# A change to a kernel

A Trainium2 kernel in raw Bass. Each change is traced through the code before it is run; then its result is given, and at the end why.

## The inputs

From the reference program:

~~~python
D_MODEL = 1024
BATCH = 1
SEQ = 512
DEPTH = 2
DEC_BATCH = 8
DEC_SEQ = 1
PAST_LEN = 4096
PAGE_SIZE = 128
N_EVEN = (DEPTH + 1) // 2
N_ODD = DEPTH // 2
GLA_HEADS = 4
GLA_DK = D_MODEL // 16
GLA_DV = D_MODEL // 8
GLA_K_WIDTH = GLA_HEADS * GLA_DK
GLA_V_WIDTH = GLA_HEADS * GLA_DV
GATE_RANK = 16
GATE_NORMALIZER = 16.0
POOL_WINDOWS = (2, 4, 8, 16)
POOL_GROUPS = len(POOL_WINDOWS)
POOL_WIDTH = D_MODEL // 2
POOL_GROUP_WIDTH = POOL_WIDTH // POOL_GROUPS
POOL_BUF = max(POOL_WINDOWS) - 1
EVEN_IN = 2 * GLA_K_WIDTH + 2 * GLA_V_WIDTH + GATE_RANK + POOL_WIDTH
RET_HEADS = 4
RET_DK = D_MODEL // RET_HEADS
RET_DV = 2 * RET_DK
RET_QK_WIDTH = RET_HEADS * RET_DK
RET_V_WIDTH = RET_HEADS * RET_DV
ODD_IN = 2 * RET_QK_WIDTH + 2 * RET_V_WIDTH
ROPE_BASE = 10000.0
D_FF = -(-8 * D_MODEL // (3 * 256)) * 256
CHUNK = 64
EPS = 1e-6
kernel_name = "hybrid_gla_pool_retnet_step"
_drawn_inputs = setup_inputs
def setup_inputs(seed: int = 0) -> dict:
    key = jax.random.key(seed)
    ks = jax.random.split(key, 24)
    f32 = jnp.float32
    def nrm(k, shape, scale):
        return jax.random.normal(k, shape, f32) * scale
    return {
        "x_prompt": nrm(ks[0], (BATCH, SEQ, D_MODEL), 1.0),
        "x_sample": nrm(ks[1], (DEC_BATCH, DEC_SEQ, D_MODEL), 1.0),
        "state_gla": nrm(ks[2], (N_EVEN, DEC_BATCH, GLA_HEADS, GLA_DK, GLA_DV), 0.5),
        "state_pool": nrm(ks[3], (N_EVEN, DEC_BATCH, POOL_BUF, POOL_WIDTH), 1.0),
        "state_ret": nrm(ks[4], (N_ODD, DEC_BATCH, RET_HEADS, RET_DK, RET_DV), 1.0),
        "norm_mix": 1.0 + nrm(ks[5], (DEPTH, D_MODEL), 0.02),
        "norm_ffn": 1.0 + nrm(ks[6], (DEPTH, D_MODEL), 0.02),
        "norm_final": 1.0 + nrm(ks[7], (D_MODEL,), 0.02),
        "w_in_even": nrm(ks[8], (N_EVEN, D_MODEL, EVEN_IN), D_MODEL ** -0.5),
        "w_gate_b": nrm(ks[9], (N_EVEN, GATE_RANK, GLA_K_WIDTH), GATE_RANK ** -0.5),
        "b_gate": nrm(ks[10], (N_EVEN, GLA_K_WIDTH), 0.1),
        "gla_gain": 1.0 + nrm(ks[11], (N_EVEN, GLA_DV), 0.02),
        "pool_w": nrm(ks[12], (N_EVEN, POOL_GROUPS, POOL_GROUP_WIDTH, POOL_GROUP_WIDTH),
                       POOL_GROUP_WIDTH ** -0.5),
        "pool_scale": 1.0 + nrm(ks[13], (N_EVEN, POOL_WIDTH), 0.02),
        "w_out_even": nrm(ks[14], (N_EVEN, GLA_V_WIDTH + POOL_WIDTH, D_MODEL),
                          (GLA_V_WIDTH + POOL_WIDTH) ** -0.5),
        "w_in_odd": nrm(ks[15], (N_ODD, D_MODEL, ODD_IN), D_MODEL ** -0.5),
        "w_out_odd": nrm(ks[16], (N_ODD, RET_V_WIDTH, D_MODEL), RET_V_WIDTH ** -0.5),
        "w_ffn_gate": nrm(ks[17], (DEPTH, D_MODEL, D_FF), D_MODEL ** -0.5),
        "w_ffn_up": nrm(ks[18], (DEPTH, D_MODEL, D_FF), D_MODEL ** -0.5),
        "w_ffn_down": nrm(ks[19], (DEPTH, D_FF, D_MODEL), D_FF ** -0.5),
    }
def setup_inputs(seed=0):
    import zlib
    import numpy as np
    out = dict(_drawn_inputs(seed))
    spreads = {}
    factors = {'norm_ffn': 2.875, 'norm_final': 2.864, 'gla_gain': 5.311, 'pool_scale': 3.709}
    for name, (base, spread) in spreads.items():
        noise = np.random.default_rng([zlib.crc32(name.encode()), seed]).standard_normal(out[name].shape)
        drawn = base * np.exp(spread * noise) if base else spread * noise
        out[name] = __import__('jax').numpy.asarray(drawn.astype(out[name].dtype))
    for name, factor in factors.items():
        out[name] = (out[name] * factor).astype(out[name].dtype)
    return out
~~~

## The kernel

This version passes the check below. Parts that the changes do not touch are left out, as marked.

~~~python
from contextlib import ExitStack
import numpy as np
import concourse.bass as bass
from concourse import mybir
F32 = mybir.dt.float32
F32R = mybir.dt.float32r
ACT = mybir.ActivationFunctionType
ALU = mybir.AluOpType
ds = bass.ds
P = 128
DM, KT = 1024, 8
NP_, NS, T = 512, 8, 520
# ... lines 13 to 19 left out
HEADS = 4
# ... lines 21 to 48 left out
def build(nc, io):
# ... lines 50 to 60 left out
    x = fixed("x", [P, KT, T], F32)
    h = [fixed("h_hi", [P, KT, T], F32R), fixed("h_lo", [P, KT, T], F32R)]
# ... lines 63 to 91 left out
    op_hi, o = region("op_hi", [P, KT, T], F32R, op_off)
    gsil, _ = region("gsil", [P, 4, T], F32, o)
    op_lo, end = region("op_lo", [P, KT, T], F32R, o)
    pbuf, o = region("pbuf", [P, 4, NS, 15], F32, op_off)
    wa_raw, o2 = region("wa_raw", [P, KT * P], F32, o)
    evs, _ = region("evs", [NS, 512], F32, o)
    wa_hi, o = region("wa_hi", [P, KT * P], F32R, o2)
    wa_lo, o = region("wa_lo", [P, KT * P], F32R, o)
# ... lines 100 to 140 left out
    with ExitStack() as ctx:
# ... lines 142 to 214 left out
        def _(sp):
# ... lines 216 to 243 left out
            sp.wait_ge(s_hhi, 3 * KT)
            sp.wait_ge(s_hlo, 3 * KT)
            sp.wait_ge(s_acc, 3 * KT)
# ... lines 247 to 264 left out
            sp.wait_ge(s_yst, 16 * KT)
# ... lines 266 to 270 left out
        def _(act):
# ... lines 272 to 291 left out
            for m in range(KT):
# ... lines 293 to 369 left out
            def ffn(l):
# ... lines 371 to 389 left out
                def down(m, size):
                    if size:
                        hi(d0 + 2 * m + 2, 0, size, (s_half, KT * l + m + 1))
# ... lines 393 to 396 left out
                with act.Fori(0, KT - 1) as m:
                    down(m, W_DOWN)
                down(KT - 1, W_FULL if l == 0 else 0)
# ... lines 400 to 406 left out
            def finish_rows(hp):
                act.wait_ge(r_sg, 4 * hp + 4)
                act.wait_ge(r_os, 8 * hp + 8)
                act.activation(t2[0:NS, 0:512], ax[3][0:NS, :], ACT.Copy).then_inc(r_osr, 1)
            def finish_turned(hp):
                act.wait_ge(r_ot, hp + 1)
                settled()
                act.activation(o32[:, ds(4 * hp, 4), NP_:T], ax[3][:, 0:32].rearrange("p (d b) -> p d b", d=4),
                               ACT.Copy).then_inc(r_osc, 1)
            def finish_root(hp):
                act.wait_ge(r_ms, hp + 1)
                act.activation(rt[:, 0:5], ax[3][:, 64:69], ACT.Sqrt, bias=eps[:, 0:1], scale=2.0).then_inc(r_rt, 1)
            def finish_copy(hp):
                act.wait_ge(r_bc, hp + 1)
                act.activation(rs[:, 0:NP_], ax[2][:], ACT.Copy)
                act.activation(rs[:, NP_:T], ax[3][:, 72:72 + NS], ACT.Copy).then_inc(r_rc, 1)
            def decay(hh, b):
                n = 8 * hh + b
                act.wait_ge(r_in[b % 4], 16 * (2 * hh + b // 4 + 1))
                settled()
                act.activation(sring[:, b % 4].rearrange("p t n -> p (t n)"), sring[:, b % 4].rearrange("p t n -> p (t n)"),
                               ACT.Copy, scale=vec[:, ds(V_GM + hh, 1)]).then_inc(r_g, 1)
            def q_first(hh, b):
                act.wait_ge(r_sn, 8 * hh + b + 1)
                act.activation(qbuf[b % 2][:, 0:512], sring[:, b % 4, 0, :], ACT.Copy, scale=qs[:, 0, b:b + 1]).then_inc(r_ta, 1)
            def sum_hi(hh, b):
                want(act, r_os, 8 * hh + b)
                act.wait_ge(r_qs, 8 * hh + b + 1)
                act.activation(th[:], qbuf[b % 2][:, 0:512], ACT.Copy).then_inc(r_th, 1)
            def head(hh):
                m0 = M_OI + 12 * hh
                first = isinstance(hh, int) and hh == 0
                def chunk(n):
                    hi(C_OI + 6 * hh + n + 2, n % 2, W_FULL, (s_mm, m0 + 2 * n + 2))
# ... lines 441 to 451 stand in the diff
                    finish_root(hh - 1)
                for b in range(BLK):
                    act.wait_ge(r_tr, 7 * hh + b + 1)
                    act.activation(vtok[:, b, :], ax[b % 2][:], ACT.Copy).then_inc(r_vh, 1)
                    if b == 1:
                        chunk(2)
                    if b == 0 and not first:
                        finish_copy(hh - 1)
                chunk(3)
                act.wait_ge(r_tr, 7 * hh + 5)
                if first:
                    act.wait_ge(r_z, 1)
                act.activation(vs[0:NS, :], ax[3][0:NS, :], ACT.Copy).then_inc(r_vsc, 1)
                def prob_hi(j):
                    act.wait_ge(r_p, 4 * hh + j + 1)
                    a, b = PROB_AT[j], PROB_AT[j + 1]
                    act.activation(prob[:, a:b], prob_raw[:, a:b], ACT.Copy).then_inc(r_ph, 1)
                decay(hh, 0)
                decay(hh, 1)
                def silu(q):
                    act.wait_ge(s_out, m0 + 8 + q + 1)
                    if not first:
# ... lines 474 to 489 stand in the diff
                    settled()
                    for b in range(2):
# ... lines 492 to 504 stand in the diff
                    act.activation(o32[:, ds(4 * hh + q, 1), 0:NP_].rearrange("p a n -> p (a n)"), ax[q % 2][:],
                                   ACT.Copy).then_inc(r_pvc, 1)
                def state(q):
                    act.wait_ge(r_st, 2 * hh + q + 1)
# ... lines 509 to 529 stand in the diff
            def out_hi(n):
# ... lines 531 to 548 stand in the diff
            finish_copy(HEADS - 1)
            for q in range(4):
                act.wait_ge(r_on, 4 * (HEADS - 1) + q + 1)
                out_hi(12 + q)
            with act.Fori(0, N_OO // 2) as i:
                for j in range(2):
                    n = 2 * i + j
                    h_hi(3, n, (s_out, M_OO + n + 1))
                    hi(C_OO + n + 2, j, W_FULL, (s_mm, M_OO + n + 1))
            ffn(1)
            act.activation(t1[:, 0:8], eps[:], ACT.Sqrt)
            for m in Y_POOL:
                act.wait_ge(s_acc, 8 * 4 + m + 1)
                act.activation(x[:, m, :], x[:, m, :], ACT.Copy, scale=gain(4, m)).then_inc(s_xg, 1)
            act.wait_ge(s_ms, 5)
            act.activation(rt[:, 0:2], ax[3][:, 64:66], ACT.Sqrt, bias=eps[:, 0:1]).then_inc(s_rt, 1)
            act.wait_ge(s_bc, 5)
            act.activation(rstd[:, 0:2 * P], ax[2][:, 0:2 * P], ACT.Copy).then_inc(s_rstd, 1)
            act.wait_ge(s_ms, 6)
            act.activation(rt[:, 2:5], ax[0][:, 66:69], ACT.Sqrt, bias=eps[:, 0:1]).then_inc(s_rt, 1)
            act.wait_ge(s_bc, 6)
            act.activation(rstd[:, 2 * P:NP_], ax[1][:, 2 * P:NP_], ACT.Copy)
            act.activation(rstd[:, NP_:T], ax[0][:, 72:72 + NS], ACT.Copy).then_inc(s_rstd, 1)
        @block.vector
        def _(dve):
# ... lines 574 to 591 left out
            for m in range(KT):
# ... lines 593 to 599 left out
            for m, t in ((KT - 2, t2), (KT - 1, t3)):
# ... lines 601 to 776 left out
            def ffn(l):
# ... lines 778 to 813 left out
                with dve.Fori(0, KT // 2 - 1) as i:
                    for j in range(2):
                        down(2 * i + j, (dm + j) % 2, W_DOWN)
                down(KT - 2, dm % 2, W_DOWN)
                if l == 0:
                    down(KT - 1, (dm + 1) % 2, W_FULL)
# ... lines 820 to 823 left out
            def finish_gate(hp, q):
                o = flat(o32, 4 * hp + q)
                dve.wait_ge(r_acc, 5 * hp + 5)
                dve.wait_ge(r_sg, 4 * hp + q + 1)
                dve.tensor_tensor(o, o, flat(rg, q), ALU.mult).then_inc(r_gd, 1)
            def finish_norm(hp, q):
                o = flat(o32, 4 * hp + q)
                dve.wait_ge(r_rc, hp + 1)
                dve.wait_ge(r_gd, 4 * hp + q + 1)
                dve.tensor_tensor(o, o, rs[:], ALU.mult).then_inc(r_on, 1)
            def new_state(hh, b):
                dve.wait_ge(r_vb, 8 * hh + b + 1)
                dve.wait_ge(r_g, 8 * hh + b + 1)
                dve.wait_ge(r_ks, hh + 1)
                for t in range(2):
                    a = dve.scalar_tensor_tensor(out=sring[:, b % 4, t, :], in0=ax[2][:], scalar=ks[:, t, b:b + 1],
                                                 in1=sring[:, b % 4, t, :], op0=ALU.mult, op1=ALU.add)
                a.then_inc(r_sn, 1)
            def q_sum(hh, b):
                dve.wait_ge(r_ta, 8 * hh + b + 1)
                buf = qbuf[b % 2][:, 0:512]
                dve.scalar_tensor_tensor(out=buf, in0=sring[:, b % 4, 1, :], scalar=qs[:, 1, b:b + 1], in1=buf,
                                         op0=ALU.mult, op1=ALU.add).then_inc(r_qs, 1)
            def sum_lo(hh, b):
                want(dve, r_os, 8 * hh + b)
                dve.wait_ge(r_th, 8 * hh + b + 1)
                dve.tensor_tensor(tl[:], qbuf[b % 2][:, 0:512], th[:].bitcast(F32), ALU.subtract).then_inc(r_tl, 1)
            def head(hh):
                m0 = M_OI + 12 * hh
                first = isinstance(hh, int) and hh == 0
                def chunk(n):
                    lo(C_OI + 6 * hh + n + 2, n % 2, W_FULL)
                if first:
                    invert(2)
                    dve.wait_ge(s_rstd, 3)
# ... lines 859 to 866 stand in the diff
                    taken(m0 + t, (M_OI + t) % 2, halves(rv, t))
                    if t == 0 and not first:
                        sum_lo(hh - 1, 7)
                    if t == 1:
                        chunk(0)
                    if t == 3:
                        chunk(1)
                dve.wait_ge(r_csr, 2)
                if first:
                    dve.wait_ge(s_xs, 16)
                if not first:
                    finish_invert(hh - 1)
                def v_lo(b):
                    dve.wait_ge(r_vh, 4 * hh + b + 1)
                    dve.tensor_tensor(vtok_lo[:, b, :], ax[b % 2][:], vtok[:, b, :].bitcast(F32), ALU.subtract).then_inc(r_trc, 1)
                def rope(t, dst, k):
                    want(dve, r_rot, 4 * hh + 2 * k)
                    want(dve, r_sg, 4 * hh)
                    for u in range(2):
                        dve.wait_ge(s_mm, m0 + t + u + 1)
                        src = ps[(M_OI + t + u) % 2][:, :, 0:HT]
                        dve.tensor_tensor(two(tmp[u]), src, halves(cs, 0), ALU.mult)
                        dve.tensor_tensor(two(tmp[2 + u]), src, halves(cs, 1), ALU.mult).then_inc(s_out, 1)
# ... lines 890 to 895 stand in the diff
                    dve.tensor_tensor(dst[:, 0, :], t0[:], t3[:], ALU.subtract).then_inc(r_rot, 1)
                    dve.tensor_tensor(dst[:, 1, :], t1[:], t2[:], ALU.add).then_inc(r_rot, 1)
                rope(4, rq, 0)
                v_lo(2)
                v_lo(3)
                chunk(2)
                if not first:
                    dve.wait_ge(r_sto, 16 * hh)
                rope(6, rk, 1)
                chunk(3)
                dve.wait_ge(r_rot, 4 * hh + 4)
                dve.tensor_copy(qs[:], rq[:, :, NP_:T])
                dve.tensor_scalar(ks[:], rk[:, :, NP_:T], 1.0 / 16, None, ALU.mult).then_inc(r_ks, 1)
                dve.wait_ge(r_vsc, hh + 1)
# ... lines 910 to 919 stand in the diff
                    dve.wait_ge(r_sc, 4 * hh + j + 1)
                    dve.wait_ge(r_d, 16 * (hh + 1))
                    n = NP_ - P * j
                    dve.tensor_tensor(prob_raw[:, PROB_AT[j]:PROB_AT[j + 1]], ax[j % 2][:, 0:n], dec[:, 0:n],
                                      ALU.mult).then_inc(r_p, 1)
                def probs_lo(j):
                    dve.wait_ge(r_ph, 4 * hh + j + 1)
                    a, b = PROB_AT[j], PROB_AT[j + 1]
                    dve.tensor_tensor(prob_lo[:, a:b], prob_raw[:, a:b], prob[:, a:b].bitcast(F32),
                                      ALU.subtract).then_inc(r_pl, 1)
                def k_lo(q):
                    dve.wait_ge(r_kh, 2 * hh + q + 1)
                    for b in range(2):
                        i = 2 * q + b
                        a = dve.scalar_tensor_tensor(out=ktok_lo[:, i, :], in0=ax[q][:, 256 * b:256 * b + 256],
                                                     scalar=vec[:, ds(V_KS + 4 * hh + i, 1)],
                                                     in1=ktok[:, i, :].bitcast(F32), op0=ALU.mult, op1=ALU.subtract)
                    a.then_inc(r_ktc, 1)
                g_tile(0)
                probs(0)
                probs(1)
                new_state(hh, 0)
                q_sum(hh, 0)
                probs_lo(0)
                probs_lo(1)
                def sequence(b):
# ... lines 946 to 972 stand in the diff
            def out_lo(n):
                k = OO_ORDER[n]
# ... lines 975 to 989 stand in the diff
                finish_norm(HEADS - 1, q)
                out_lo(11 + q)
            out_lo(15)
            with dve.Fori(0, N_OO // 2) as i:
                for j in range(2):
                    n = 2 * i + j
                    dve.wait_ge(s_xl, 16)
                    residual(M_OO + n, (M_OO + j) % 2, n)
                    h_lo(3, n)
                    lo(C_OO + n + 2, j, W_FULL)
            ffn(1)
            def last_squares(part, c0, c1):
                dve.wait_ge(*((s_half, 2 * KT), (s_mm, M_D[1] + KT))[part])
                dve.tensor_tensor(x[:, KT - 1, c0:c1], ps[(M_D[1] + KT - 1) % 2][:, part, 0:HT], x[:, KT - 1, c0:c1],
                                  ALU.add).then_inc(s_x7, 1)
                dve.wait_ge(s_x7, part + 1)
                dve.wait_ge(s_acc, 8 * 4 + 7)
                dve.tensor_tensor(sq[:, c0:c1], x[:, KT - 1, c0:c1], x[:, KT - 1, c0:c1], ALU.mult).then_inc(s_sql, 1)
            for part, (a, b, blocks) in enumerate(Y_PARTS):
                last_squares(part, HT * part, HT * part + HT)
                dve.wait_ge(s_rt, 5 + part)
                dve.reciprocal(rr[:, blocks[0]:blocks[-1] + 1], rt[:, blocks[0]:blocks[-1] + 1]).then_inc(s_rr, 1)
                dve.wait_ge(s_rstd, 5 + part)
# ... lines 1013 to 1016 left out
        def _(pool):
            pool.memset(eps[:], EPS).then_inc(s_eps, 1)
            pool.memset(qmask[:], 0.0).then_inc(s_qz, 1)
            def squares(n, m, ready):
# ... lines 1021 to 1025 left out
                elif n == 0 and m >= KT - 2:
                    pool.wait_ge(s_acc, m)
                    pool.wait_ge(s_sq0, m - (KT - 2) + 1)
# ... lines 1029 to 1034 left out
            for m in range(KT):
# ... lines 1036 to 1057 left out
            for n, m0 in ((1, M_EO), (2, M_D[0])):
                for m in range(KT):
# ... lines 1060 to 1076 left out
                pool.wait_ge(r_acc, 5 * hp + 4)
                pool.wait_ge(r_osc, hp + 1)
                src = o32[:, ds(4 * hp, 4), NP_:T]
                pool.tensor_tensor(t1[:, 0:4 * NS].rearrange("p (d b) -> p d b", d=4), src, src, ALU.mult).then_inc(r_sq, 1)
                pool.wait_ge(r_sq, 5 * hp + 4)
                pool.tensor_tensor(t1[:, 4 * NS:6 * NS], t1[:, 0:2 * NS], t1[:, 2 * NS:4 * NS], ALU.add).then_inc(r_sq, 1)
                pool.wait_ge(r_sq, 5 * hp + 5)
                pool.tensor_tensor(t0[:, NP_:T], t1[:, 4 * NS:5 * NS], t1[:, 5 * NS:6 * NS], ALU.add).then_inc(r_acc, 1)
            def head(hh, last=False):
                first = isinstance(hh, int) and hh == 0
                if not first:
                    squares_decode(hh - 1)
                for b in range(NS):
                    pool.wait_ge(r_sn, 8 * hh + b + 1)
                    pool.sem_inc(s_pstep, 1)
                    pool.dma_start(io["ret_s"][ds(4 * b + hh, 1)].rearrange("a p n -> p (a n)"),
                                   sring[:, b % 4, :, :].rearrange("p t n -> p (t n)")).then_inc(r_so[b % 4], 16)
                    if b + 3 < NS or not last:
                        if b or not first:
                            pool.wait_ge(r_so[(b + 3) % 4], 16 * (2 * hh + (b + 3) // 4))
                            pool.wait_ge(r_qs, 8 * hh + b)
                            pool.sem_inc(s_pstep, 1)
                        dec_load(hh + (b + 3) // NS, (b + 3) % NS)
                    if b == 1 and not last:
# ... lines 1101 to 1107 stand in the diff
                pool.dma_start(io["ret_p"][ds(hh, 1)].rearrange("a p n -> p (a n)"),
                               rst[:].rearrange("p t n -> p (t n)")).then_inc(r_sto, 16)
            pool.wait_ge(s_mm, M_OI)
            pool.memset(vs[:].bitcast(F32), 0.0).then_inc(r_z, 1)
            pool.dma_start(dec[:], io["dec"][0]).then_inc(r_d, 16)
            for b in range(3):
                dec_load(0, b)
            pool.wait_ge(s_ms, 3)
            head(0)
            with pool.Fori(1, HEADS - 1) as hh:
                head(hh)
            head(HEADS - 1, last=True)
            squares_decode(HEADS - 1)
            pool.wait_ge(r_ms, 4)
            for n, m0 in ((3, M_OO), (4, M_D[1])):
                for m in range(KT if n == 3 else KT - 1):
                    squares(n, m, (s_out, m0 + m + 1))
            pool.wait_ge(s_xg, len(Y_POOL))
            for part, (a, b, _) in enumerate(Y_PARTS):
                pool.wait_ge(s_rstd, 5 + part)
                for m in Y_POOL:
                    pool.tensor_tensor(x[:, m, a:b], x[:, m, a:b], rstd[:, a:b], ALU.mult).then_inc(s_yp, 1)
        @block.tensor
        def _(pe):
            def product(m, par, ks_, lhs, rhs, first, last, before=None, after=None, count=True, banks=None, free=None):
# ... lines 1133 to 1135 left out
                for n, (kw, kx) in enumerate(ks_):
                    if before:
                        before(kx)
                    for q, (a, b) in enumerate(((0, 0), (0, 1), (1, 0))):
                        for t in range(2):
                            ins = pe.matmul(dst[t], lhs(a, kw), rhs[b][:, kx, HT * t:HT * t + HT],
                                            start=(first and n == 0 and q == 0), stop=(last and n == len(ks_) - 1 and q == 2))
                    if after:
                        after(n)
                if count:
                    ins.then_inc(s_mm if last else s_half, 1)
# ... lines 1147 to 1150 left out
            KS = [(k, k) for k in range(KT)]
# ... lines 1152 to 1174 left out
            def h_ready(n):
                return lambda k: pe.wait_ge(s_hlo, 8 * n + k + 1)
            def wa(a, k):
                return (wa_hi, wa_lo)[a][:, k * P:k * P + P]
            def e_tile(name):
                m = E_AT[name]
                if name == "a":
                    product(m, m % 2, KS, wa, h, True, True, before=h_ready(0), banks=[ax[t][:, 0:HT] for t in range(2)])
# ... lines 1183 to 1203 left out
                else:
                    i = E_TILES.index(name)
                    c = i // 2
                    before = None
                    if name == "q0":
                        before = lambda k: pe.wait_ge(*((s_wlo0, 1) if k < KT // 2 else (s_wlo, 1)))
                    else:
                        pe.wait_ge(s_wlo, c + 1)
                    after = {"q1": lambda k: {NORM_0_AFTER[0]: norm_sum, NORM_0_AFTER[1]: norm_spread}
                                   .get(k, lambda n: None)(0),
                             "g2": lambda k: gla_sum() if k == GLA_SUM_AFTER else None,
                             "g3": lambda k: gla_spread(GLA_SPREAD_AFTER.index(k)) if k in GLA_SPREAD_AFTER else None}\
                        .get(name)
                    product(m, m % 2, KS, weights(c % 2, P * (i % 2), 256), h, True, True, before=before,
                            after=after, free={"q1": 0, "k0": 1}.get(name))
# ... lines 1219 to 1324 left out
            def eo_part(n, j, ks_, before=None):
                m = M_EO + 2 * n + j
                product(m, m % 2, [(k, k) for k in ks_], weights(n % 2, P * j, 256), (op_hi, op_lo), ks_[0] == 4,
                        ks_[-1] == 3, before=before, count=ks_[-1] == 3)
# ... lines 1329 to 1332 left out
            for j in range(2):
                eo_part(0, j, EO_HEADS, before=(lambda k: pe.wait_ge(s_oplo, k + 5)) if j == 0 else None)
# ... lines 1335 to 1338 left out
            def norm_inside(n):
                def after(k):
                    if k == 4:
                        norm_sum(n)
                    if k == KT - 1:
                        norm_spread(n)
                return after
            def ffn(l):
                c0, m0, d0, dm = C_F[l], M_F[l], C_D[l], M_D[l]
                def pair(i, first=False):
                    for j in range(2):
                        n = 2 * i + j
                        pe.wait_ge(s_wlo, c0 + n + 1)
                        for u in range(2):
                            start = first and j == 0 and u == 0
                            product(m0 + 2 * n + u, (m0 + u) % 2, KS, weights(j, P * u, 256), h, True, True,
                                    before=h_ready(1 + 2 * l) if start else None,
                                    after=norm_inside(1 + 2 * l) if start else None)
# ... lines 1357 to 1362 left out
                def down(m, u, check=False):
                    for half in range(2):
                        pe.wait_ge(s_wlo, d0 + 2 * m + half + 1)
                        product(dm + m, (dm + u) % 2, [(k, 11 * half + k) for k in range(11)], weights(half, 0, P),
                                (hid_hi, hid_lo), half == 0, half == 1, before=hid_ready if check else None)
                with pe.Fori(0, KT // 2 - l) as i:
                    for u in range(2):
                        down(2 * i + u, u, check=u == 0)
                if l == 1:
                    down(KT - 2, 0)
            ffn(0)
            def dec_out(hh, b):
                if b == 0:
                    pe.wait_ge(r_vl, hh + 1)
                    if isinstance(hh, int) and hh == 0:
                        pe.wait_ge(r_sel, 3)
                pe.wait_ge(r_tl, 8 * hh + b + 1)
                for part in (th, tl):
                    ins = pe.matmul(ax[3][:], osel[:, NS - 1 - b:NS - 1 - b + P], part[:], start=(b == 0 and part is th),
                                    stop=(b == NS - 1 and part is tl))
                ins.then_inc(r_os, 1)
            def turn_out(hp):
                pe.wait_ge(r_osr, hp + 1)
                pe.sem_inc(s_tstep, 1)
                for d in range(4):
                    ins = pe.transpose(ax[3][:, NS * d:NS * d + NS], t2[0:NS, P * d:P * d + P], ident[0:NS, 0:NS])
                ins.then_inc(r_ot, 1)
            def finish_sum(hp):
                pe.wait_ge(r_acc, 5 * hp + 5)
                mean_square(t0, 64, r_ms)
            def finish_spread(hp):
                pe.wait_ge(r_rr, hp + 1)
                spread(2, 72, 0, r_bc)
# ... lines 1396 to 1407 stand in the diff
                            pe.wait_ge(r_stc, 2 * hh - 1 + b)
                    else:
                        pe.wait_ge(r_trc, 4 * hh + b - 1)
                    pe.wait_ge(s_out, m0 + 4)
                    for q in range(4):
                        ins = pe.transpose(ax[b % 2][:, P * q:P * q + P], rv[:, q, P * b:P * b + P], ident[:])
                    ins.then_inc(r_tr, 1)
                def turn_vs():
                    if not first:
                        pe.wait_ge(r_rc, hh)
                    for q in range(4):
                        ins = pe.transpose(ax[3][0:NS, P * q:P * q + P], rv[:, q, NP_:T], ident[:])
                    ins.then_inc(r_tr, 1)
                def scores(j):
                    pe.wait_ge(r_rot, 4 * hh + 4)
                    pe.wait_ge(*((r_trc, 4 * hh + 3 + j) if j < 2 else (r_p, 4 * hh + j - 1)))
                    for t in range(2):
                        ins = pe.matmul(ax[j % 2][:, 0:NP_ - P * j], rk[:, t, P * j:P * j + P], rq[:, t, P * j:NP_],
                                        start=(t == 0), stop=(t == 1))
                    ins.then_inc(r_sc, 1)
                def turn_k(q):
                    pe.wait_ge(r_p, 4 * hh + 3 + q)
                    for b in range(2):
# ... lines 1431 to 1434 left out
                def pv(q):
                    pe.wait_ge(*((r_ktc, 2 * hh + q + 1) if q < 2 else (r_pvc, 4 * hh + q - 1)))
                    if q == 0:
                        pe.wait_ge(r_pl, 4 * hh + 4)
                    for j in range(BLK):
                        for n, (v, p_) in enumerate(((vtok, prob), (vtok_lo, prob), (vtok, prob_lo))):
                            ins = pe.matmul(ax[q % 2][:, P * j:NP_], v[:, j, P * q:P * q + P],
                                            p_[:, PROB_AT[j]:PROB_AT[j + 1]], start=(j == 0 and n == 0),
                                            stop=(j == BLK - 1 and n == 2))
                    ins.then_inc(r_pv, 1)
                def state(q):
                    pe.wait_ge(r_pvc, 4 * hh + 3 + q)
                    for j in range(BLK):
                        for n, (k, v) in enumerate(((ktok, vtok), (ktok_lo, vtok), (ktok, vtok_lo))):
                            ins = pe.matmul(ax[q][:], k[:, j, P * q:P * q + P], v[:, j, :], start=(j == 0 and n == 0),
                                            stop=(j == BLK - 1 and n == 2))
                    ins.then_inc(r_st, 1)
                def spread_v(b):
                    want(pe, r_sn, 8 * hh + b)
                    if b == 0:
                        pe.wait_ge(r_vl, hh + 1)
                        if first:
                            pe.wait_ge(r_sel, 3)
                            pe.wait_ge(s_rstd, 3)
# ... lines 1459 to 1471 stand in the diff
                tile_(4)
                if not first:
                    finish_spread(hh - 1)
                turn_v(0)
                turn_v(1)
                tile_(5)
                turn_v(2)
                turn_v(3)
                tile_(6)
                tile_(7)
                turn_vs()
                tile_(8)
# ... lines 1484 to 1515 stand in the diff
            last = HEADS - 1
            def out_part(n, k):
                if k == 0:
                    pe.wait_ge(s_wlo, C_OO + n + 1)
                if n == 0:
# ... lines 1521 to 1528 stand in the diff
                meanwhile.get(k, lambda: None)()
            for n, ks_ in ((0, (9, 10, 11)), (1, (9, 10)), (0, (12, 13, 14, 15)), (1, (11, 12, 13, 14, 15))):
                for k in ks_:
                    out_part(n, k)
            with pe.Fori(1, N_OO // 2) as i:
                for j in range(2):
                    n = 2 * i + j
                    pe.wait_ge(s_wlo, C_OO + n + 1)
                    product(M_OO + n, (M_OO + j) % 2, [(k, k) for k in OO_ORDER], weights(j, 0, P), (o_hi, o_lo), True,
                            True)
            ffn(1)
            def y_sum(part):
                bank = ax[(3, 0)[part]]
                blocks = Y_PARTS[part][2]
                for src, ready, count in ((acc, s_acc, 8 * 4 + 7), (sq, s_sql, part + 1)):
                    pe.wait_ge(ready, count)
                    for i in blocks:
                        a = BLOCKS[i][0]
                        ins = pe.matmul(bank[:, 64 + i:65 + i], src[:, a:a + P], ones[:, 0:1],
                                        start=(src is acc and i == blocks[0]), stop=(src is sq), skip_group_check=True)
                ins.then_inc(s_ms, 1)
            def y_spread(part):
                pe.wait_ge(s_rr, 5 + part)
                for i in Y_PARTS[part][2]:
# ... lines 1553 to 1556 left out
            m = M_D[1] + KT - 1
# ... lines 1558 to 1576 left out
def down_chunks(w):
    return w.reshape(2, 11, P, KT, P).transpose(3, 0, 2, 1, 4).reshape(N_D, P, W_DOWN)
def gate_up(gate, up):
    g, u = (m.reshape(KT, P, FT, P) for m in (gate, up))
# ... lines 1581 to 1600 left out
def kernel(**inputs):
# ... lines 1602 to 1608 left out
    for hh in range(HEADS):
# ... lines 1610 to 1613 left out
    arrays = dict(
        x=np.concatenate([v["x_prompt"][0], v["x_sample"][:, 0]]).T.reshape(KT, P, T).transpose(1, 0, 2),
# ... lines 1616 to 1618 left out
        w_a=np.pad(we[:, 1536:1552], ((0, 0), (0, P - 16))).reshape(KT, P, P).transpose(1, 0, 2).reshape(P, KT * P),
# ... lines 1620 to 1629 left out
    outs = dict(y=(P, KT, T), gla_p=(P, 2, P), gla_s=(P, 2, NS, P), rows=(P, 4, NS + 1, 15),
# ... lines 1631 to 1645 left out
~~~

## The check

Each version is built for the chip and then run in the instruction-level simulator with its race detector on. The run must end, and the outputs must be finite and agree with the reference within bounds. A version can fail by a data race, a semaphore race, a deadlock, NaN or inf, wrong values, a read of memory that it has not written, or a refusal by the build. The simulator fills memory that was never written with NaN and refuses most reads of bytes that still belong to an earlier tile.

## Change 1, to the kernel above

~~~diff
--- before.py
+++ after.py
@@ -441,11 +441,10 @@
                 if first:
                     root(2)
                 else:
-                    q_first(hh - 1, 7)
                     sum_hi(hh - 1, 7)
+                    finish_rows(hh - 1)
                 chunk(0)
                 if not first:
-                    finish_rows(hh - 1)
                     finish_turned(hh - 1)
                 chunk(1)
                 if not first:
@@ -474,16 +473,18 @@
                         act.wait_ge(r_gd, 4 * hh)
                     act.activation(rg[:, q, :], tmp[q][:], ACT.Silu).then_inc(r_sg, 1)
                 silu(0)
+                q_first(hh, 0)
                 prob_hi(0)
                 prob_hi(1)
                 decay(hh, 2)
-                q_first(hh, 0)
+                sum_hi(hh, 0)
+                q_first(hh, 1)
                 silu(1)
-                sum_hi(hh, 0)
                 prob_hi(2)
                 prob_hi(3)
                 decay(hh, 3)
-                q_first(hh, 1)
+                sum_hi(hh, 1)
+                q_first(hh, 2)
                 chunk(4)
                 for q in range(2):
                     act.wait_ge(r_tr, 7 * hh + 6 + q)
@@ -492,13 +493,14 @@
                         a = act.activation(ktok[:, 2 * q + b, :], ax[q][:, 256 * b:256 * b + 256], ACT.Copy,
                                            scale=vec[:, ds(V_KS + 4 * hh + 2 * q + b, 1)])
                     a.then_inc(r_kh, 1)
-                sum_hi(hh, 1)
-                silu(2)
-                q_first(hh, 2)
-                silu(3)
                 sum_hi(hh, 2)
                 q_first(hh, 3)
+                silu(2)
                 decay(hh, 4)
+                sum_hi(hh, 3)
+                q_first(hh, 4)
+                silu(3)
+                decay(hh, 5)
                 def pv(q):
                     act.wait_ge(r_pv, 4 * hh + q + 1)
                     settled()
@@ -509,21 +511,19 @@
                     act.activation(rst[:, q, :], ax[q][:], ACT.Copy).then_inc(r_stc, 1)
                 pv(0)
                 pv(1)
-                chunk(5)
-                sum_hi(hh, 3)
-                q_first(hh, 4)
-                decay(hh, 5)
-                pv(2)
-                pv(3)
                 sum_hi(hh, 4)
                 q_first(hh, 5)
                 decay(hh, 6)
-                state(0)
+                chunk(5)
+                pv(2)
+                pv(3)
                 sum_hi(hh, 5)
                 q_first(hh, 6)
                 decay(hh, 7)
+                state(0)
+                sum_hi(hh, 6)
+                q_first(hh, 7)
                 state(1)
-                sum_hi(hh, 6)
             head(0)
             with act.Fori(1, HEADS) as hh:
                 head(hh)
@@ -531,18 +531,17 @@
                 k = OO_ORDER[n]
                 act.activation(o_hi[:, k, :], o32[:, k, :], ACT.Copy).then_inc(s_ohi, 1)
             out_hi(0)
-            q_first(HEADS - 1, 7)
+            sum_hi(HEADS - 1, 7)
             out_hi(1)
-            sum_hi(HEADS - 1, 7)
             out_hi(2)
+            finish_rows(HEADS - 1)
             out_hi(3)
-            finish_rows(HEADS - 1)
             out_hi(4)
+            finish_turned(HEADS - 1)
             out_hi(5)
-            finish_turned(HEADS - 1)
             out_hi(6)
+            finish_root(HEADS - 1)
             out_hi(7)
-            finish_root(HEADS - 1)
             act.wait_ge(r_sto, 16 * HEADS)
             for n in range(8, 12):
                 out_hi(n)
@@ -859,8 +858,6 @@
                     dve.wait_ge(r_cs, 16)
                     for i in range(2):
                         dve.tensor_tensor(cs[:, i, :], cs[:, i, :], rstd[:], ALU.mult).then_inc(r_csr, 1)
-                if not first:
-                    q_sum(hh - 1, 7)
                 for t in range(4):
                     if t == 2 and not first:
                         dve.wait_ge(r_os, 8 * hh)
@@ -890,6 +887,11 @@
                         if k == 0 and u == 0:
                             v_lo(0)
                             v_lo(1)
+                        if k == 1 and u == 0 and not first:
+                            for q in range(4):
+                                finish_gate(hh - 1, q)
+                            finish_norm(hh - 1, 0)
+                            finish_norm(hh - 1, 1)
                     if k == 0:
                         want(dve, r_stc, 2 * hh)
                     dve.wait_ge(s_out, m0 + t + 2)
@@ -910,10 +912,8 @@
                 dve.wait_ge(r_z, 1)
                 dve.tensor_tensor(vs[32:32 + NS, :], ax[3][0:NS, :], vs[0:NS, :].bitcast(F32), ALU.subtract).then_inc(r_vl, 1)
                 if not first:
-                    for q in range(4):
-                        finish_gate(hh - 1, q)
-                    for q in range(4):
-                        finish_norm(hh - 1, q)
+                    finish_norm(hh - 1, 2)
+                    finish_norm(hh - 1, 3)
                 def g_tile(q):
                     taken(m0 + 8 + q, (M_OI + q) % 2, two(tmp[q]))
                 def probs(j):
@@ -946,27 +946,24 @@
                     new_state(hh, b)
                     sum_lo(hh, b - 1)
                     q_sum(hh, b)
+                sequence(1)
                 g_tile(1)
                 probs(2)
                 probs(3)
-                sequence(1)
+                sequence(2)
                 probs_lo(2)
                 probs_lo(3)
                 chunk(4)
+                sequence(3)
                 k_lo(0)
                 k_lo(1)
                 g_tile(2)
-                sequence(2)
+                sequence(4)
                 g_tile(3)
-                sequence(3)
-                new_state(hh, 4)
+                sequence(5)
                 chunk(5)
-                sum_lo(hh, 3)
-                q_sum(hh, 4)
-                sequence(5)
                 sequence(6)
-                new_state(hh, 7)
-                sum_lo(hh, 6)
+                sequence(7)
             head(0)
             with dve.Fori(1, HEADS) as hh:
                 head(hh)
@@ -975,15 +972,14 @@
                 dve.wait_ge(s_ohi, n + 1)
                 dve.tensor_tensor(o_lo[:, k, :], o32[:, k, :], o_hi[:, k, :].bitcast(F32), ALU.subtract).then_inc(s_olo, 1)
             out_lo(0)
-            q_sum(HEADS - 1, 7)
-            out_lo(1)
             sum_lo(HEADS - 1, 7)
-            for n in range(2, 8):
+            for n in range(1, 6):
                 out_lo(n)
             for q in range(4):
                 finish_gate(HEADS - 1, q)
+            out_lo(6)
             finish_invert(HEADS - 1)
-            for n in range(8, 12):
+            for n in range(7, 12):
                 out_lo(n)
             finish_norm(HEADS - 1, 0)
             for q in range(1, 4):
@@ -1101,7 +1097,7 @@
                         pool.wait_ge(r_p, 4 * hh + 4)
                         pool.sem_inc(s_pstep, 1)
                         pool.dma_start(dec[:], io["dec"][ds(hh + 1, 1)].rearrange("a p n -> p (a n)")).then_inc(r_d, 16)
-                    for q in {4: (0, 1), 5: (2,), 6: (3,)}.get(b, ()):
+                    for q in {5: (0, 1), 6: (2,), 7: (3,)}.get(b, ()):
                         squares_prompt(hh, q)
                 pool.wait_ge(r_stc, 2 * hh + 2)
                 pool.sem_inc(s_pstep, 1)
@@ -1396,12 +1392,12 @@
             def head(hh):
                 m0 = M_OI + 12 * hh
                 first = isinstance(hh, int) and hh == 0
-                def tile_(t):
+                def tile_(t, inside=None):
                     if t % 2 == 0:
                         pe.wait_ge(s_wlo, C_OI + 6 * hh + t // 2 + 1)
                     start = first and t == 0
                     product(m0 + t, (M_OI + t) % 2, KS, weights((t // 2) % 2, P * (t % 2), 256), h, True, True,
-                            before=h_ready(2) if start else None, after=norm_inside(2) if start else None)
+                            before=h_ready(2) if start else None, after=norm_inside(2) if start else inside)
                 def turn_v(b):
                     if b < 2:
                         if not first:
@@ -1459,13 +1455,11 @@
                     pe.matmul(ax[2][:], vsel[0:64, b:b + 1].to_broadcast([64, P]), vs[:], start=True, stop=True).then_inc(r_vb, 1)
                 tile_(0)
                 if not first:
-                    dec_out(hh - 1, 6)
+                    dec_out(hh - 1, 7)
                 tile_(1)
                 if not first:
-                    dec_out(hh - 1, 7)
+                    turn_out(hh - 1)
                 tile_(2)
-                if not first:
-                    turn_out(hh - 1)
                 tile_(3)
                 if not first:
                     finish_sum(hh - 1)
@@ -1484,32 +1478,32 @@
                 scores(0)
                 scores(1)
                 spread_v(0)
-                tile_(9)
+                tile_(9, lambda k: spread_v(1) if k == KT // 2 else None)
                 scores(2)
                 scores(3)
-                spread_v(1)
+                dec_out(hh, 0)
+                spread_v(2)
                 tile_(10)
                 turn_k(0)
                 turn_k(1)
-                dec_out(hh, 0)
-                spread_v(2)
-                tile_(11)
                 dec_out(hh, 1)
                 spread_v(3)
+                tile_(11)
+                dec_out(hh, 2)
+                spread_v(4)
                 pv(0)
                 pv(1)
-                dec_out(hh, 2)
-                spread_v(4)
+                dec_out(hh, 3)
+                spread_v(5)
                 pv(2)
                 pv(3)
-                dec_out(hh, 3)
-                spread_v(5)
-                state(0)
                 dec_out(hh, 4)
                 spread_v(6)
-                state(1)
+                state(0)
                 dec_out(hh, 5)
                 spread_v(7)
+                state(1)
+                dec_out(hh, 6)
             head(0)
             with pe.Fori(1, HEADS) as hh:
                 head(hh)
@@ -1521,8 +1515,8 @@
                     pe.wait_ge(s_olo, k + 1)
                 product(M_OO + n, (M_OO + n) % 2, [(OO_ORDER[k], OO_ORDER[k])], weights(n % 2, 0, P), (o_hi, o_lo),
                         k == 0, k == 15, count=k == 15)
-            meanwhile = {0: lambda: dec_out(last, 6), 2: lambda: dec_out(last, 7), 4: lambda: turn_out(last),
-                         6: lambda: finish_sum(last), 8: lambda: finish_spread(last)}
+            meanwhile = {1: lambda: dec_out(last, 7), 3: lambda: turn_out(last), 5: lambda: finish_sum(last),
+                         7: lambda: finish_spread(last)}
             for k in range(9):
                 out_part(0, k)
                 out_part(1, k)
~~~

### Trace

1. Hunks in order.
 - ACT head start: drops `q_first(hh - 1, 7)`, pulls `finish_rows(hh - 1)` before `chunk(0)`. Touches qbuf, th, t2, ax[3], r_ta, r_th, r_osr.
 - ACT middle: the q_first/sum_hi/decay chain moves earlier relative to silu, pv and state; `q_first(hh, 7)` is now before `state(1)`.
 - ACT tail: sum_hi 7 and the finish steps come earlier among the out_hi calls.
 - DVE head: drops the opening `q_sum(hh - 1, 7)`; gates 0-3 and norms 0-1 move into the second rope; norms 2-3 stay.
 - DVE sequence: regular `sequence(1..7)`, so q_sum 7 ends the head.
 - DVE tail: drops q_sum 7; sum_lo after out_lo(0); gates after out_lo(5); invert after out_lo(6).
 - Pool: squares_prompt moves from b=4,5,6 to b=5,6,7.
 - PE: `tile_` takes `inside`; dec_out 6 moves into its own head; turn_out is after tile_1; spread_v(1) is inside tile_9; `meanwhile` keys become 1,3,5,7.

2. Does the chain deadlock in its first trips?
 - spread_v(0) lets DVE run new_state 0, which needs only r_vb, decay 0 and r_ks. probs 0 and 1 before it need scores(0) and scores(1), issued before tile_9. g_tile(0) needs tile_8.
 - spread_v(1) inside tile_9 has `want(pe, r_sn, 8 * hh + b)`, so it needs new_state 0 only. Nothing on that path needs tile_9, so PE proceeds.
 - ACT runs silu(0), q_first 0, prob_hi 0 and 1, decay 2, sum_hi 0 (r_qs 1), q_first 1 (r_sn 2). DVE runs q_sum 0, probs_lo, then new_state 1, sum_lo 0, q_sum 1. Each wait is met by an earlier item of another queue.

3. Middle trips.
 - PE after tile_9: scores(2) and scores(3) need r_p 1 and 2; dec_out 0 needs sum_lo 0, done in sequence(1); then spread_v 2.
 - DVE g_tile(1), probs 2 and 3, new_state 2, sum_lo 1. That last needs ACT sum_hi 1, behind silu(1), prob_hi 2 and 3, and decay 3. silu(1) and prob_hi 2 and 3 follow from g_tile(1) and probs, decay 3 from its load issued at Pool b=0; r_os 1 is dec_out 0.
 - DVE chunk(4) needs ACT chunk(4) behind q_first 2, which needs r_sn 3 only. sequence(3) needs spread_v 3, behind tile_10, turn_k (r_p 4) and dec_out 1 (sum_lo 1). ACT sum_hi 2 sits behind the k copies, which need turn_k.
 - sequence(4): spread_v 4 follows tile_11 and dec_out 2. tile_11's bank held tile_9, taken by g_tile(1). decay 4 is behind silu(2), and g_tile(2) precedes sequence(4).

4. Last trips.
 - sequence(5): spread_v 5 follows pv(0), pv(1), which need k_lo and r_pl 4, both issued before. ACT sum_hi 4 follows its pv copies. decay 5 follows silu(3), whose g_tile(3) precedes sequence(5).
 - DVE chunk(5) waits for ACT chunk(5), behind sum_hi 4, q_first 5 (new_state 5) and decay 6 (load issued at Pool b=3). No return dependency.
 - sequence(6): spread_v 6 follows pv(2), pv(3), dec_out 4. sum_hi 5 follows ACT pv(3).
 - sequence(7): decay 7 precedes ACT state(0). PE state(0) needs r_pvc 3. dec_out 5, spread_v 7 follow; sum_hi 6 needs r_os 6; q_first 7 needs r_sn 8; q_sum 7 ends. dec_out 6 needs sum_lo 6, inside sequence(7). The chain ends.

5. Can q_first overwrite a qbuf slot still being read? q_first b reuses the slot of b-2. It waits r_sn b+1 from new_state b. sum_lo b-2 sits in `sequence(b - 1)`, before new_state b on DVE, and its r_th wait covers sum_hi b-2. Across heads, qbuf[1] of b=7 is read by `sum_lo(hh - 1, 7)` at t=0, before new_state 1 of the next head. For q_first 7, sum_lo 5 is in sequence(6). The reuse is ordered.

6. sring reuse: Pool loads (b+3) into slot (b-1)%4 after `r_qs, 8 * hh + b`, meaning q_sum b-1, which itself followed q_first b-1. At b=0 of the next head it requires q_sum 7, now issued earlier. Loads 6 and 7 are issued at b=3 and 4, before any moved squares_prompt, so decays 6 and 7 cannot be held by them.

7. Head boundary, hh=1.
 - ACT sum_hi 7 wants r_os 7 (dec_out 6, end of PE head 0) and r_qs 8. DVE takes tile 0, then sum_lo 7 needs r_th 8. PE dec_out 7 follows tile_0 and needs r_tl 8. ACT finish_rows needs r_os 8 and does not need tile_1.
 - chunk(0) then needs tile_1, free by now; turn_out after tile_1 needs r_osr. finish_turned needs r_ot, and Pool r_osc. finish_sum after tile_3 needs r_acc 5 of that head.
 - DVE's t==2 wait for r_os is met by dec_out 7, which precedes tile_1.

8. ax[3]: dec_out 7 finishes, finish_rows reads it, turn_out waits r_osr, finish_turned reads, and the sum is gated by r_acc. turn_vs waits r_rc; next dec_out 0 waits r_vl, after both vs reads. Each overwrite has its wait.

9. t2 is written earlier by finish_rows. silu(2) read it on ACT, and `r_sg, 4 * hp + 4` covers that. Could Pool's squares_prompt use t2 as scratch? Its body is left out, but finish_rows carried only r_sg and r_os before as well, with no path from Pool's b=5 squares to it, so a t2 scratch would already have raced. squares_decode shows t0 and t1.

10. Moved gates. At k==1, u==0 DVE holds tile 6's s_mm. `r_acc, 5 * hp + 5` closes Pool's reads of o32 and follows r_osc. norm 0 needs r_rc: ACT finish_copy after vtok 0, with finish_spread after tile_4 fed by finish_invert before rope(4). PE has passed tile_6, so these are issued; ACT's chunk(2) comes after finish_copy. rs, rg and o32 also had to survive rope(6) under the earlier order, so rk and tmp do not overlay them. silu's r_gd wait is met earlier.

11. spread_v(1) in an open group: the product accumulates in a ps bank and the matmul writes ax[2]. The PSUM page of the Trainium skill states that `first_mm` clears bits only in the bank and quadrants it writes, so the sum in ps survives. new_state 0 has finished reading ax[2], by r_sn. `after(n)` gets n=0..7, so k==4 fires once.

12. t0 and t1: Pool squares come later. rope(4) writes tmp only after finish_invert, which hangs on r_rt, r_ms, r_acc 5hp+5. Pool b=5 waits for pv copies (body left out), and on ACT these follow all four silu calls.

13. Tail. dec_out 7 after k=1 needs sum_lo 7, after out_lo(0); ACT sum_hi 7 precedes out_hi(1). finish_rows follows out_hi(2); dec_out needs olo 2 only. turn_out after k=3 needs olo 4: out_hi(3) follows finish_rows. finish_turned follows out_hi(4). Gates after out_lo(5) need r_acc 20, from Pool. finish_sum after k=5 needs olo 6, which out_lo(5) gave before the gates. finish_root follows out_hi(6); PE k=6 needs out_lo(6). finish_invert then serves r_rr; k=7 needs out_lo(7), then finish_spread, and finish_copy later. No cycle.

14. Weighing: no fault is found. The riskiest new access is spread_v(1) writing ax[2] inside tile_9, closed by `want(pe, r_sn, 8 * hh + b)`. The bodies of `settled` and `squares_prompt` are left out and remain the doubt. The forecast is that the version passes.

Verdict before the run: it passes the check (chance of passing: 86 in 100).

### Result

The version passed the check.

## Why change 1 passed

A near version deadlocked:

~~~text
DeadlockException: Deadlock detected!
simulate(): machine quiescent with 44 timeline(s) still parked — deadlock:
  core 0 I-2152: parked on SemWait { wait: SyncWait { sync_type: semaphore, id: 224, ant_name: Some("ret_dec_sum_hi"), wait_mode: sem_ge_imm, wait_value: Some(4), wait_reg: None }, receive_overhead_ns: 7 }
  core 0 I-292: parked on SemWait { wait: SyncWait { sync_type: semaphore, id: 102, ant_name: Some("weights_hi"), wait_mode: sem_ge_reg, wait_value: None, wait_reg: Some("SP_tmp_289") }, receive_overhead_ns: 0 }
[cut]
~~~

From that version to this one:

~~~diff
--- before.py
+++ after.py
@@ -498,7 +498,7 @@
                 silu(2)
                 decay(hh, 4)
-                silu(3)
                 sum_hi(hh, 3)
                 q_first(hh, 4)
+                silu(3)
                 decay(hh, 5)
                 def pv(q):
~~~

The easiest place to break is the g-tile stretch of ACT and DVE. ACT issues `sum_hi(hh, 3)`, `q_first(hh, 4)`, then `silu(3)`. DVE issues `sequence(4)`, then `g_tile(3)`. `silu(3)` waits on `s_out` for `g_tile(3)`. `sequence(4)` contains `sum_lo(hh, 3)`, which waits `r_th, 8 * hh + 3 + 1`, and only `sum_hi(hh, 3)` gives that count. With `sum_hi(hh, 3)` above `silu(3)` the chain is acyclic: sum_hi 3 needs r_qs 4 from sequence(3) and r_os 3 from dec_out 2.

The near version has the same calls, with `silu(3)` above `sum_hi(hh, 3)`. ACT then waits for g_tile(3), DVE cannot reach it past sum_lo 3, and sum_lo 3 waits for the sum_hi queued behind silu(3). The message fits: I-2152 is parked on "ret_dec_sum_hi" with value 4, which in head 0 is 8·0 + 3 + 1. That this name is `r_th` is likely, since the declaration is not printed. The parked "weights_hi" wait is likely a follower.

The rule comes from the code: each engine's in-order stream must issue an increment before a wait whose release depends on it.

The trace in hindsight. Steps 2 to 4 carried the verdict by walking the queues. Step 3 checked decay 4 against silu(2) and step 4 checked decay 5 against silu(3), but step 3, at sequence(4), never named `sum_lo(hh, 3)` or that `sum_hi(hh, 3)` stands above `silu(3)`, the very line the near run turns on.

Step 13's "dec_out needs olo 2 only" holds for the count of out_lo calls alone: dec_out 7 also waits `r_tl` at 8·3 + 7 + 1 = 32, as the same step's earlier sentence implies.

Step 9 (t2 as scratch, "would already have raced"), step 10 (no overlay of rk and tmp) and step 12 (squares_prompt's waits) rest on left-out lines or inference. The pass leaves no simulator fault from these doubts in this run; it proves nothing about the chip.

To carry over. When calls are reordered on one in-order engine, check for every wait moved up whether its producer on the other engine sits behind an item that needs a call now queued below that wait, here `silu(3)` against `sum_hi(hh, 3)`.
